# A change to a kernel

A Trainium2 kernel in raw Bass. Each change is traced through the code before it is run; then its result is given, and at the end why.

## The inputs

From the reference program:

~~~python
D_MODEL = 1024
BATCH = 1
SEQ = 512
DEPTH = 2
CHUNK = 64
EPS = 1e-6
HEAD_DIM = 64
H_A = D_MODEL // (2 * HEAD_DIM)
A_PREV_CHUNKS = 8
MAX_REL_DIST = 256
H_B = D_MODEL // (2 * HEAD_DIM)
H_B_KV = H_B // 4
B_WINDOW = 128
B_PREV_CHUNKS = B_WINDOW // CHUNK
ATTN_PROJ = 3 * H_A * HEAD_DIM + H_B * HEAD_DIM + 2 * H_B_KV * HEAD_DIM
D_INNER = 2 * D_MODEL
SSM_HEAD_DIM = 64
SSM_HEADS = D_INNER // SSM_HEAD_DIM
SSM_GROUPS = 4
SSM_STATE = 128
SSM_CONV = 4
SSD_CHUNK = 64
SSM_CONV_CH = D_INNER + 2 * SSM_GROUPS * SSM_STATE
SSM_PROJ = D_INNER + SSM_CONV_CH + SSM_HEADS
D_FF = ((8 * D_MODEL // 3 + 127) // 128) * 128
FFN_CONV = 3
N_A_LAYERS = DEPTH // 2
N_B_LAYERS = DEPTH - N_A_LAYERS
CONV_WIDTH = 31
DIFF_HEADS = 8
DIFF_HEAD_DIM = 64
DIFF_V_DIM = 2 * DIFF_HEAD_DIM
ROT_DIM = DIFF_HEAD_DIM // 4
ROPE_THETA = 500000.0
Q_BLOCK = 128
MEM_TOKENS = 256
MEM_HEADS = 4
MEM_HEAD_DIM = D_MODEL // MEM_HEADS
FFN_HIDDEN = -(-(8 * D_MODEL) // (3 * 256)) * 256
def setup_inputs(seed=0):
    out = dict(first_inputs(seed))
    for name, value in second_inputs(seed + 1).items():
        if name != "x":
            out[name + "_2"] = value
    return out
def setup_inputs(seed=0):
    import zlib
    import numpy as np
    out = dict(_drawn_inputs(seed))
    spreads = {}
    factors = {'q_norm_a': 7.153,
     'k_norm_a': 7.672,
     'q_norm_b': 5.0,
     'k_norm_b': 4.255,
     'ffn_conv_b': 3.245,
     'norm_mix_2': 5.823,
     'norm_mem_2': 8.0,
     'norm_ffn_2': 4.509,
     'norm_final_2': 25.63,
     'conv_b_pw1_2': 8.0,
     'conv_b_dw_2': 4.812,
     'conv_ln_g_2': 4.957,
     'conv_ln_b_2': 8.0,
     'conv_b_pw2_2': 5.491,
     'kv_norm_2': 6.828,
     'diff_lambda_q1_2': 3.634,
     'diff_lambda_k1_2': 7.067,
     'diff_lambda_k2_2': 7.846,
     'diff_subln_g_2': 170.124,
     'sinks': 64.0}
    for name, (base, spread) in spreads.items():
        noise = np.random.default_rng([zlib.crc32(name.encode()), seed]).standard_normal(out[name].shape)
        drawn = base * np.exp(spread * noise) if base else spread * noise
        out[name] = __import__('jax').numpy.asarray(drawn.astype(out[name].dtype))
    for name, factor in factors.items():
        out[name] = (out[name] * factor).astype(out[name].dtype)
    return out
~~~

## The kernel

This version passes the check below. Parts that the changes do not touch are left out, as marked.

~~~python
import math
from contextlib import ExitStack
import numpy as np
import concourse.bass as bass
from concourse import mybir
F32 = mybir.dt.float32
F32R = mybir.dt.float32r
BF16 = mybir.dt.bfloat16
I32 = mybir.dt.int32
ALU = mybir.AluOpType
ACT = mybir.ActivationFunctionType
AX_X = mybir.AxisListType.X
ds = bass.ds
P = 128
# ... lines 15 to 17 left out
NT = S // P
# ... lines 19 to 23 left out
NSTATE = 128
SSMH = 32
M = 256
CONVW = 31
RMS_EPS = 1e-6
LN_EPS = 1e-5
MASKED = -1e30
LAMBDA_INIT = 0.8 - 0.6 * math.exp(-0.3 * 1)
# ... lines 32 to 38 stand in the diff
    ("ffn_in0", 2 * KF, KD), ("ffn_out0", KD, KF),
    ("ssm_in", 41, KD), ("ssm_out", KD, KI),
    ("ffn_in1", 2 * KF, KD), ("ffn_out1", KD, KF),
    ("pw1", 2 * KD, KD), ("mem_kv0", 2 * KD, KD), ("pw2", KD, KD),
    ("mem_q0", KD, KD), ("mem_out0", KD, KD),
    ("glu_in0", 2 * KF, KD), ("glu_out0", KD, KF),
    ("diff_kv", 2 * KD, KD), ("diff_q", KD, KD), ("mem_kv1", 2 * KD, KD), ("diff_out", KD, KD),
    ("mem_q1", KD, KD), ("mem_out1", KD, KD),
# ... lines 47 to 59 left out
NCST = sum(n for _, n in CONSTS)
# ... lines 61 to 65 left out
class Stream:
    def __init__(self, name, chunks, kc, slab0, chunk0):
        self.name, self.chunks, self.kc = name, chunks, kc
# ... lines 69 to 73 left out
    for name, chunks, kc in STREAMS:
# ... lines 75 to 81 left out
def each(eng, n, body, peel=0, tail=0, start=0):
    first = start + peel
# ... lines 84 to 100 left out
    def __init__(self, scores, nk, scale, sink=None, rel=None):
        self.scores, self.nk, self.scale, self.sink, self.rel = scores, nk, scale, sink, rel
# ... lines 103 to 110 left out
def build(nc, A, out, stages=ALL):
# ... lines 112 to 114 left out
    with ExitStack() as ctx:
        sems = {}
        def sem(name):
            if name not in sems:
                sems[name] = ctx.enter_context(nc.semaphore(name))
            return sems[name]
# ... lines 121 to 123 left out
        def sb(name, shape, dt=F32):
            t = nc.alloc_sbuf_tensor_at(name, [shape[0] if shape[0] > 1 else 1] + list(shape[1:]), dt, offset=cursor[0])
            n = int(np.prod(shape[1:])) * (2 if dt == BF16 else 4)
            cursor[0] += (n + 31) // 32 * 32
            high[0] = max(high[0], cursor[0])
            assert cursor[0] <= nc.sbuf_usable_end, (name, cursor[0] - nc.sbuf_usable_end)
            return t
# ... lines 131 to 135 left out
        ident = sb("ident", [P, P])
# ... lines 137 to 157 left out
        a_prob_t = sb("a_prob_t", [P, PROBS, S])
        a_pt_t = sb("a_pt_t", [P, 2, S])
        a_stat = sb("a_stat", [P, 5, 64])
        v_tmp = a_prob_t[:, 0:2, :]
        q_root_t = a_prob_t[:, 2:4, :]
        a_common = cursor[0]
        qk = sb("qk", [P, 13, S])
        v_tok = sb("v_tok", [P, NT, 640])
        alibi_b = sb("alibi_b", [P, 8, 256], BF16)
# ... lines 167 to 173 stand in the diff
        rel_dram = nc.dram_tensor("rel_table", [8, 767], F32)
        cursor[0] = a_common
        m_q = sb("m_q", [P, KD, S])
        m_k = sb("m_k", [P, KD, M])
        m_v = sb("m_v", [P, M // P, D])
        behind_m = cursor[0]
        cursor[0] = x_start
# ... lines 181 to 186 left out
        d_v = sb("d_v", [P, NT, D])
# ... lines 188 to 194 left out
        o_r = sb("o_r", [P, NT * KD])
        o_diag = a_pt_t
# ... lines 197 to 228 left out
        s_xt = sb("s_xt", [P, 2, NT, S])
        s_st = sb("s_st", [P, 2, NT - 1, S])
        s_cb = sb("s_cb", [P, 2, NT, P])
        bank = [ctx.enter_context(nc.psum_tensor(f"bank{i}", [P, 512], F32)) for i in range(8)]
        NORM_BANK = bank[7]
        def col(name, c=0):
            return cols[:, ds(COL[name] + c, 1)] if not isinstance(c, int) else cols[:, COL[name] + c:COL[name] + c + 1]
        w_landed = [sem(f"w_landed{i}") for i in range(SLOTS)]
        w_split = sem("w_split")
        w_half = sem("w_half")
        w_used = sem("w_used")
        chunk_done = sem("chunk_done")
        bank_free = sem("bank_free")
        const_in = sem("const_in")
        x_in = [sem(f"x_in{c}") for c in range(KD)]
        init_done = sem("init_done")
        x_new, x_sq, x_hi, x_lo, x_acc = (sem(n) for n in ("x_new", "x_sq", "x_hi", "x_lo", "x_acc"))
        acc_zero = sem("acc_zero")
        nrm_sum, nrm_root, nrm_ready = (sem(n) for n in ("nrm_sum", "nrm_root", "nrm_ready"))
        dve_step = sem("dve_step")
        f_gate, f_tap, f_conv, f_silu, f_prod, f_hi, f_lo, f_up = (
            sem(n) for n in ("f_gate", "f_tap", "f_conv", "f_silu", "f_prod", "f_hi", "f_lo", "f_up"))
        out_ready, out_done = sem("out_ready"), sem("out_done")
        q_sq, q_sum, q_root, q_rec, q_ready = (sem(n) for n in ("q_sq", "q_sum", "q_root", "q_rec", "q_ready"))
        v_new, v_turned, v_ready = (sem(n) for n in ("v_new", "v_turned", "v_ready"))
        a_score, a_max, a_exp, a_prob, a_turn, a_pt, a_pv, a_oh, a_ol = (
            sem(n) for n in ("a_score", "a_max", "a_exp", "a_prob", "a_turn", "a_pt", "a_pv", "a_oh", "a_ol"))
# ... lines 256 to 273 stand in the diff
                            nk, k0 = (P, 0) if t == 0 else (2 * P, P * (t - 1))
                            vcol = 512 + 64 * half
                            bias = [(ident_b[:], alibi_b[:, h, 256 - nk:256], 0, nk)]
                        qc = pair if pair < 4 else 8 + pair - 4
                        scores = [(qk[lo:hi, qc, t * P:(t + 1) * P], qk[lo:hi, kc, k0:k0 + nk], 0, nk)] + bias
                        u = Unit(scores, nk, 0.125, None if pair < 4 else sink_c[:, h:h + 1],
                                 h if pair < 4 else None)
                        u.pv = [(v_tok[:, k0 // P + kt, vcol:vcol + 64], kt, pair, lo, hi, t)
                                for kt in range(nk // P)]
                        units.append(u)
                groups.append((first, len(units), [pair]))
            return units, groups
        UNITS = {"attn": attn_units()}
        def mem_units():
            units, groups = [], []
            for h in range(KD // 2):
                first = len(units)
                for t in range(NT):
                    scores = [(m_q[:, 2 * h + k, t * P:(t + 1) * P], m_k[:, 2 * h + k, :], 0, M) for k in range(2)]
                    u = Unit(scores, M, 0.0625)
                    u.pv = [(m_v[:, kt, (2 * h + d) * P:(2 * h + d + 1) * P], kt, 2 * h + d, 0, P, t)
                            for d in range(2) for kt in range(M // P)]
                    units.append(u)
                groups.append((first, len(units), [2 * h, 2 * h + 1]))
            return units, groups
        UNITS["mem"] = mem_units()
        def diff_units():
            units, groups = [], []
            for h in range(KD):
                first = len(units)
                for t in range(NT):
                    nk = P * (t + 1)
                    for comp in range(2):
                        lo, hi = 64 * comp, 64 * comp + 64
                        u = Unit([(d_q[lo:hi, h, t * P:(t + 1) * P], d_k[lo:hi, h, 0:nk], 0, nk),
# ... lines 309 to 318 left out
        m_landed, m_half, m_split = sem("m_landed"), sem("m_half"), sem("m_split")
        r_rot, r_t, r_c, r_done = sem("r_rot"), sem("r_t"), sem("r_c"), sem("r_done")
        y_hi, y_lo = sem("y_hi"), sem("y_lo")
        tab_in, tab_pos, tab_red, tab_sin, tab_done = (sem(n) for n in ("tab_in", "tab_pos", "tab_red", "tab_sin", "tab_done"))
        lam_in, lam_sum, lam_exp = sem("lam_in"), sem("lam_sum"), sem("lam_exp")
        o_dia, o_bc = sem("o_dia"), sem("o_bc")
        o_raw, o_sq, o_sum, o_root, o_new = (sem(n) for n in ("o_raw", "o_sq", "o_sum", "o_root", "o_new"))
        c_gate, c_sig, c_new, c_dia, c_pe, c_step, c_out = (
            sem(n) for n in ("c_gate", "c_sig", "c_new", "c_dia", "c_pe", "c_step", "c_out"))
        c_msum, c_mrow, c_cent, c_csq, c_cacc, c_norm, c_silu = (
            sem(n) for n in ("c_msum", "c_mrow", "c_cent", "c_csq", "c_cacc", "c_norm", "c_silu"))
        s_tap, s_conv, s_xbc_done, s_v, s_e, s_tp, s_tokd, s_eld = (
            sem(n) for n in ("s_tap", "s_conv", "s_xbc_done", "s_v", "s_e", "s_tp", "s_tokd", "s_eld"))
        s_turn, s_copied, s_cbp, s_cbd, s_xw_d, s_xd_d, s_u, s_state = (
            sem(n) for n in ("s_turn", "s_copied", "s_cbp", "s_cbd", "s_xw_d", "s_xd_d", "s_u", "s_state"))
        s_bc, s_exp, s_mask, s_dec, s_cp, s_m, s_y, s_yb, s_yz, s_sq, s_sum, s_root, s_yn = (
            sem(n) for n in ("s_bc", "s_exp", "s_mask", "s_dec", "s_cp", "s_m", "s_y", "s_yb", "s_yz", "s_sq", "s_sum",
                             "s_root", "s_yn"))
        s_yh, s_yl, s_e0, s_zd = sem("s_yh"), sem("s_yl"), sem("s_e0"), sem("s_zd")
        s_split, s_rec = sem("s_split"), sem("s_rec")
        block = ctx.enter_context(nc.Block())
        @block.sync
        def _(sp):
            def load_stream(st):
                w = A["w_" + st.name]
                def turn(i, chunks):
                    for j in range(chunks):
                        k = 0
                        for t, nb in enumerate(st.slabs):
                            o = j * st.per + t
                            slot = (st.slab0 + o) % SLOTS
                            sp.wait_ge(w_split, st.slab0 + o + 1 + i * 4 * st.per)
                            src = w[ds(4 * i + j, 1), :, k * P:(k + nb) * P] if not isinstance(i, int) \
                                else w[4 * i + j:4 * i + j + 1, :, k * P:(k + nb) * P]
                            sp.dma_start(w_raw[:, slot, 0:nb * P], src.rearrange("a p n -> (a p) n")) \
                                .then_inc(w_landed[slot], 16)
                            k += nb
# ... lines 356 to 363 left out
        def _(pool):
            pool.memset(ident[:], 0.0).then_inc(init_done, 1)
# ... lines 366 to 371 left out
            if "attn" in stages:
                pool.memset(flip[:], 0.0).then_inc(flip_done, 1)
# ... lines 374 to 376 left out
            def split_stream(st, first=None):
                def turn(i, chunks, between=None):
                    for j in range(chunks):
                        for t, nb in enumerate(st.slabs):
                            o = j * st.per + t
                            if between is not None and o == SLOTS:
                                between()
                            s = st.slab0 + o
                            slot = s % SLOTS
                            n = slice(0, nb * P)
                            pool.wait_ge(w_half, s + 1 + i * 4 * st.per)
                            pool.tensor_tensor(w_lo[:, slot, n], w_raw[:, slot, n], w_hi[:, slot, n].bitcast(F32),
                                               ALU.subtract).then_inc(w_split, 1)
# ... lines 390 to 405 left out
            def ssm_weights():
                pool.wait_ge(s_tokd, 2)
                for g in range(NGRP):
# ... lines 409 to 413 left out
                    pool.tensor_tensor(xw, x[:, 0:NT - 1], by_head(s_tok[:, 2], g, NT - 1), ALU.mult).then_inc(s_xw_d, 1)
                    pool.wait_ge(s_xw_d, g + 1)
                    pool.tensor_tensor(x, x, by_head(s_tok[:, 0], g, NT), ALU.mult).then_inc(s_xd_d, 1)
# ... lines 417 to 420 left out
        def _(pe):
# ... lines 422 to 424 left out
            def gemm(st, hi, lo, n, ready, after=None, peel=0, tail=0, start=0, stop=None, after_i=None):
                def chunk(c, j, i):
# ... lines 427 to 429 left out
                    for t, nb in enumerate(st.slabs):
                        slot = (st.slab0 + j * st.per + t) % SLOTS
                        pe.wait_ge(w_split, SLOTS + st.slab0 + c * st.per + t + 1)
                        for q in range(nb):
# ... lines 434 to 437 left out
                            last = k == st.kc - 1
                            pe.matmul(b, wh, hi[:, k, 0:n], start=(k == 0), stop=False)
                            pe.matmul(b, wh, lo[:, k, 0:n], start=False, stop=False)
                            mm = pe.matmul(b, wl, hi[:, k, 0:n], start=False, stop=last)
                            k += 1
                        mm.then_inc(w_used, 1)
                    if after is not None:
                        after(c, j)
                    if after_i is not None:
                        after_i(c, j, i)
                each(pe, stop or st.chunks, chunk, peel, tail, start)
            def v_turn(src, v, new, n, bnk):
                pe.wait_ge(bank_free, new)
                pe.wait_ge(v_ready, v + 1)
                for t in range(n // P):
                    mm = pe.transpose(bnk[:, t * P:(t + 1) * P], src[:, t * P:(t + 1) * P], ident[:])
# ... lines 454 to 504 stand in the diff
            def attn():
                st = ST["attn_in"]
                def fin(c):
                    if isinstance(c, int) and c >= 13:
                        v_turn(v_tmp[:, c % 2, :], c - 13, BANKS + st.chunk0 + c + 1, S, bank[5 + c % 2])
                        return
                    pe.wait_ge(q_sq, c + 1)
# ... lines 512 to 516 left out
                def after(c, j):
                    first_sum(c, j)
                    if isinstance(c, int) and c == 0:
                        pe.wait_ge(cst_ready, 4)
# ... lines 521 to 532 left out
                gemm(ST["attn_out"], oh, ol, S, lambda k: pe.wait_ge(a_ol, k + 1))
            vt, au, at, ag, ap = [0], [0], [0], [0], [0]
# ... lines 535 to 544 left out
            def mem(l):
# ... lines 546 to 548 left out
                g0 = ag[0]
                attention(*UNITS["mem"])
                gemm(ST[f"mem_out{l}"], oh, ol, S, lambda k: pe.wait_ge(a_ol, g0 + k + 1))
            def diff():
# ... lines 553 to 577 left out
                g0 = ag[0]
                def out(g):
                    pe.wait_ge(o_sq, g + 1)
                    for t in range(NT):
                        mm = pe.matmul(NORM_BANK[:, NT * g + t:NT * g + t + 1], sq[:, g % 2, t * P:(t + 1) * P],
                                       ones[:, 0:1], start=True, stop=True, skip_group_check=True)
                    mm.then_inc(o_sum, 1)
# ... lines 585 to 592 left out
                gemm(ST["diff_out"], oh, ol, S, lambda k: pe.wait_ge(a_ol, g0 + k + 1))
            def conf():
                st = ST["pw1"]
                def conv(p, q):
# ... lines 597 to 599 left out
                    for n in range(CPE):
                        mm = pe.matmul(bank[5 + q][:], c_diag[:, q, n, :], c_u[:, q, n:n + S],
                                       start=(n == 0), stop=(n == CPE - 1))
                    mm.then_inc(c_pe, 1)
# ... lines 604 to 620 left out
                gemm(ST["pw2"], oh, ol, S, lambda k: pe.wait_ge(a_ol, c_ol[0] + k + 1))
                ag[0] += KD
            c_ol = ag
            def ssm():
                st = ST["ssm_in"]
                acs_of = lambda c: slice(c * P, (c + 1) * P)
                def after(c, j):
                    first_sum(c, j)
                    if isinstance(c, int) and c == 3:
# ... lines 630 to 634 left out
                        pe.matmul(bank[4][:, 3 * P:4 * P], ones[0:32, :], s_dt[:, 2, 0:P], start=True, stop=True,
                                  skip_group_check=True).then_inc(s_tp, 1)
                gemm(st, xh, xl, S, x_ready(KD * nrm[0]), after, peel=4)
                pe.wait_ge(s_xbc_done, 24)
                def prepare(g, r):
                    if r < 4:
# ... lines 641 to 646 left out
                        for t in range(NT):
                            mm = pe.transpose(b[:, acs_of(t)], s_xbc[:, 8 + 4 * g + r, acs_of(t)], ident[:])
                        mm.then_inc(s_turn, 1)
# ... lines 650 to 652 left out
                    for t in range(NT):
                        mm = pe.matmul(bank[4][:, acs_of(t)], s_xbc[:, g, acs_of(t)], s_xbc[:, 4 + g, acs_of(t)],
                                       start=True, stop=True, skip_group_check=True)
                    mm.then_inc(s_cbp, 1)
                    pe.wait_ge(s_copied, 5 * g + 3)
                    for t in range(NT):
                        mm = pe.transpose(bank[5][:, acs_of(t)], s_xbc[:, g, acs_of(t)], ident[:])
                    mm.then_inc(s_turn, 1)
                def inflow(g):
# ... lines 662 to 664 left out
                    for t in range(NT - 1):
                        mm = pe.matmul(bank[4 + t][:], s_xbc[:, g, acs_of(t)], s_st[:, g % 2, t, :], start=True, stop=True)
                    mm.then_inc(s_u, 1)
# ... lines 668 to 673 left out
                pe.wait_ge(bank_free, BANKS + st.chunk0 + st.chunks)
                for n in range(SSMH + 7):
# ... lines 676 to 683 left out
                    if 0 <= k < SSMH:
                        pe.wait_ge(s_exp, k + 1)
                        pe.matmul(bank[k % 2][:], ident_b[:], masks_b[:, 2:3, :].broadcast_to([P, NT, P]),
                                  start=False, stop=True, skip_group_check=True).then_inc(s_mask, 1)
                    k = n - 2
                    if 0 <= k < SSMH:
                        g, f = k // 8, k // 2
                        lo = 64 * (k % 2)
# ... lines 692 to 700 left out
                        for t in range(NT):
                            mm = pe.matmul(y[:, acs_of(t)], s_xt[:, g % 2, t, h], s_dk[:, k % 3, acs_of(t)],
                                           start=True, stop=(t == 0), skip_group_check=True)
                            if t:
                                mm = pe.matmul(y[:, acs_of(t)], s_st[:, g % 2, t - 1, h], s_ea[:, k % 3, acs_of(t)],
                                               start=False, stop=True, skip_group_check=True)
                        mm.then_inc(s_y, 1)
# ... lines 708 to 713 left out
                    if n % 2 == 0 and 0 <= f < KI:
# ... lines 715 to 717 left out
                        pe.matmul(NORM_BANK[:], ones[:], sq[:, f % 2, :], start=(f % 4 == 0), stop=(f % 4 == 3),
                                  skip_group_check=True).then_inc(s_sum, 1)
# ... lines 720 to 753 left out
        def _(dve):
            nrm = [0]
            steps = [0]
# ... lines 757 to 775 left out
            def residual(st, gain, bias=None):
                zero_acc()
                k0 = KD * nrm[0]
                def chunk(c, j, i):
                    b = bank[(st.chunk0 + j) % BANKS]
                    dve.wait_ge(w_used, SLOTS + st.slab0 + (c + 1) * st.per)
                    if bias is None:
                        dve.tensor_tensor(xt_(c), b[:], xt_(c), ALU.add).then_inc(bank_free, 1)
                    else:
                        dve.scalar_tensor_tensor(xt_(c), b[:], col(bias, c), xt_(c), ALU.add, ALU.add).then_inc(bank_free, 1)
# ... lines 786 to 789 left out
            def step(ins):
                ins.then_inc(dve_step, 1)
                steps[0] += 1
                dve.wait_ge(dve_step, steps[0])
            def attention(units, groups, peers=1, out=None, lam=None):
                U = len(units)
                u0, t0, g0 = au[0], at[0], ag[0]
                ends = {last: (g, chunks) for g, (_, last, chunks) in enumerate(groups)}
                nch = len(groups[0][2])
                for s_ in range(U + 6):
                    for lag, do in out or ():
                        if s_ - lag in ends:
                            do(ends[s_ - lag][0])
# ... lines 803 to 809 stand in the diff
                        else:
                            step(dve.tensor_scalar(a_stat[:, 0, cs], a_stat[:, 0, cs], u.scale, u.sink,
# ... lines 812 to 818 stand in the diff
                        if u.sink is not None:
                            step(dve.tensor_tensor(a_stat[:, 2, cs], a_stat[:, 2, cs], a_stat[:, 3, cs], ALU.add))
                        step(dve.reciprocal(a_stat[:, 4, cs], a_stat[:, 2, cs]))
                        pr = a_prob_t[:, r % PROBS, 0:u.nk]
                        if peers == 1:
                            dve.tensor_scalar(pr, pr, a_stat[:, 4, cs], None, ALU.mult).then_inc(a_prob, 1)
                        elif r % 2 == 0:
                            step(dve.tensor_scalar(pr, pr, a_stat[:, 4, cs], None, ALU.mult))
                        else:
                            step(dve.tensor_scalar(a_stat[:, 4, cs], a_stat[:, 4, cs], lam, None, ALU.mult))
# ... lines 829 to 836 stand in the diff
                                              ALU.subtract).then_inc(a_ol, 1)
                au[0] += U
                at[0] += U // peers
                ag[0] += len(groups) * nch
            au, at, ag = [0], [0], [0]
            vt = [0]
            def row(t, c):
# ... lines 844 to 884 left out
            def diff(s):
# ... lines 886 to 905 left out
                dve.tensor_reduce(lam_e[:, 0:2], lam_t, AX_X, ALU.add).then_inc(lam_sum, 1)
# ... lines 907 to 927 left out
                def raw(g):
                    dve.wait_ge(a_pv, a_pv0 + NT * (g + 1))
                    dve.tensor_copy(d_q[:, g, :], bank[5 + g % 2][:]).then_inc(o_raw, 1)
                def diagonal(g):
# ... lines 932 to 934 left out
                    dve.tensor_tensor(o_diag[:, g % 2, :].rearrange("p (a n) -> p a n", n=P),
                                      ident[:].unsqueeze(1).broadcast_to([P, NT, P]), r, ALU.mult).then_inc(o_dia, 1)
# ... lines 937 to 940 left out
                def lower(g):
                    dve.wait_ge(a_oh, g0 + g + 1)
                    dve.scalar_tensor_tensor(ol[:, g, :], d_q[:, g, :], 1.0 - LAMBDA_INIT, oh[:, g, :].bitcast(F32),
                                             ALU.mult, ALU.subtract).then_inc(a_ol, 1)
                a_pv0, g0 = at[0], ag[0]
# ... lines 946 to 962 left out
            def ssm(s):
# ... lines 964 to 966 left out
                def softplus_and_sums():
# ... lines 968 to 985 left out
                    for c in range(NT):
                        cs = slice(c * P, (c + 1) * P)
                        ins = dve.tensor_tensor_scan(s_acs[:, cs], ones[0:32, :], t(4)[:, cs], 0.0, ALU.mult, ALU.add)
                        step(ins)
                    last = s_acs.rearrange("p (a n) -> p a n", a=NT)[:, :, P - 1:P]
                    dve.tensor_tensor(t(2)[:, 0:P].rearrange("p (a n) -> p a n", a=NT),
                                      ident[0:32, 0:32].unsqueeze(1).broadcast_to([32, NT, 32]),
                                      last.broadcast_to([32, NT, 32]), ALU.mult).then_inc(s_e0, 1)
# ... lines 994 to 1028 left out
                def state(g, n):
                    dve.wait_ge(s_u, g + 1)
                    st_ = s_st[:, g % 2]
                    if n == 0:
                        dve.tensor_copy(st_[:, 0, :], bank[4][:]).then_inc(s_state, 1)
# ... lines 1034 to 1038 left out
                    dve.tensor_tensor(st_[:, n, :], bank[4 + n][:], st_[:, n, :], ALU.add).then_inc(s_state, 1)
# ... lines 1040 to 1093 left out
            def conf(s):
# ... lines 1095 to 1111 left out
                with dve.Fori(0, KD // 2) as i:
# ... lines 1113 to 1118 left out
                    for n in range(nst):
                        for q in range(2):
                            p, tap = 2 * i + q, CPE + n
                            w, src, y = col("dw_w", CONVW * p + tap), c_u[:, q, tap:tap + S], row(c_y, p)
                            if n == 0:
                                dve.tensor_scalar(y, src, w, col("dw_b", p), ALU.mult, ALU.add).then_inc(c_step, 1)
                            else:
                                dve.wait_ge(c_step, k0 + 2 * n + q - 1)
                                dve.scalar_tensor_tensor(y, src, w, y, ALU.mult, ALU.add).then_inc(c_step, 1)
# ... lines 1128 to 1154 left out
                def low(c):
                    dve.wait_ge(a_oh, ag[0] + c + 1)
                    dve.tensor_tensor(ol[:, c, :], c_s[:, c % 2, :], oh[:, c, :].bitcast(F32), ALU.subtract)\
                        .then_inc(a_ol, 1)
# ... lines 1159 to 1205 left out
            def ffn(si, so, s, conv):
                norm_recip()
                st = ST[si]
                if conv:
                    dve.memset(f_g[:, 0:2], 0.0).then_inc(dve_step, 1)
                    steps[0] += 1
                    dve.wait_ge(dve_step, steps[0])
# ... lines 1213 to 1255 left out
            dve.tensor_copy(ident_b[:], ident[:]).then_inc(cst_ready, 1)
# ... lines 1257 to 1261 left out
            if set(stages) & {"attn", "diff", "ssm"}:
                dve.wait_ge(cst_in, 16)
                dve.tensor_copy(masks_b[:], cst[:, 0:3 * P].rearrange("p (a n) -> p a n", a=3)).then_inc(cst_ready, 1)
                dve.tensor_copy(head_ones[:], cst[:, 3 * P:4 * P]).then_inc(cst_ready, 1)
                dve.tensor_copy(alibi_b[:], cst[:, 4 * P:].rearrange("p (a n) -> p a n", a=8)).then_inc(cst_ready, 1)
                dve.wait_ge(cst_ready, 4)
# ... lines 1268 to 1290 left out
        def _(act):
# ... lines 1292 to 1298 left out
            def prepare_x(ready, k0, gain):
                def chunk(c, j, i):
# ... lines 1301 to 1303 left out
                    act.activation(xh_(c), xt_(c), ACT.Copy, scale=col(gain, c)).then_inc(x_hi, 1)
                return chunk
            def half(s, slot, rounds):
                act.wait_ge(w_landed[slot], 16 * rounds)
                act.wait_ge(w_used, s + 1)
                act.activation(w_hi[:, slot, :], w_raw[:, slot, :], ACT.Copy).then_inc(w_half, 1)
            def next_half(st, j, i):
                for t in range(st.per):
# ... lines 1312 to 1314 left out
                    half(o + 4 * st.per * i, o % SLOTS, o // SLOTS + 1 + i * st.per)
            def residual(st, gain):
# ... lines 1317 to 1322 left out
                each(act, KD, chunk, peel=KD if st.slab0 + st.chunks * st.per == SLABS else 0)
            def norm_root(k=None):
                nrm[0] += 1
                act.wait_ge(nrm_sum, nrm[0])
                act.activation(root, NORM_BANK[:], ACT.Sqrt, scale=1.0 / D, bias=eps[:, 0:1]).then_inc(nrm_root, 1)
            def attention(units, groups, peers=1, out=None, oh_lag=4):
                U = len(units)
                u0, t0, g0 = au[0], at[0], ag[0]
                ends = {last: (g, chunks) for g, (_, last, chunks) in enumerate(groups)}
                nch = len(groups[0][2])
                for s_ in range(U + 6):
                    for lag, do in out or ():
                        if s_ - lag in ends:
                            do(ends[s_ - lag][0])
                    if s_ < U:
                        u, cs = units[s_], slice(s_, s_ + 1)
                        act.wait_ge(a_max, u0 + s_ + 1)
                        if s_ >= PROBS:
# ... lines 1341 to 1361 stand in the diff
                            act.activation(oh[:, ch, :], bank[5 + ch % 2][:], ACT.Copy).then_inc(a_oh, 1)
                au[0] += U
                at[0] += U // peers
                ag[0] += len(groups) * nch
            au, at, ag = [0], [0], [0]
            a_aux = sem("a_aux")
            vt = [0]
            def row(t, c):
                return t[:, c, :] if isinstance(c, int) else t[:, ds(c, 1), :].rearrange("p a n -> p (a n)")
            def value(dst, v, vc, j, n):
                act.wait_ge(v_turned, v + 1)
                act.activation(dst[:, :, ds(vc * P, P)], bank[5 + j % 2][:, 0:n].rearrange("p (a n) -> p a n", n=P),
                               ACT.Copy).then_inc(v_ready, 1)
            def mem_kv(l, before):
# ... lines 1376 to 1381 left out
                act.activation(m_hi[:], m_in[:], ACT.Copy).then_inc(m_half, 1)
# ... lines 1383 to 1395 left out
            def diff(s):
# ... lines 1397 to 1406 left out
                act.activation(lam_e[:, 2:4], lam_e[:, 0:2], ACT.Exp).then_inc(lam_exp, 1)
# ... lines 1408 to 1419 left out
                for c in range(KD):
                    act.activation(xh[:, c, :], xt[:, c, :], ACT.Copy, scale=col("norm_mix2_1", c)).then_inc(y_hi, 1)
                each(act, KD, lambda c, j, i: next_half(q, j, i))
                chunk = mem_kv(1, q.slab0 + KD)
                def square(g):
                    act.wait_ge(o_raw, g + 1)
                    act.activation(sq[:, g % 2, :], d_q[:, g, :], ACT.Square).then_inc(o_sq, 1)
                def upper(g):
                    act.wait_ge(o_new, g + 1)
                    act.activation(oh[:, g, :], d_q[:, g, :], ACT.Copy, scale=1.0 - LAMBDA_INIT)\
                        .then_inc(a_oh, 1)
                attention(*UNITS["diff"], peers=2, out=((5, square),))
                act.wait_ge(o_sum, KD)
                act.activation(o_r[:], NORM_BANK[:, 0:NT * KD], ACT.Sqrt, scale=1.0 / P, bias=eps[:, 1:2]).then_inc(o_root, 1)
                for c in range(2 * KD):
                    chunk(c)
                    if c < KD:
                        upper(c)
                residual(ST["diff_out"], GAIN[nxt[s]])
            def ssm(s):
# ... lines 1440 to 1445 stand in the diff
                    next_half(st, j, i)
                    if isinstance(c, int) and c == 0:
                        act.wait_ge(s_e0, 1)
                        act.activation(t(1), t(1), ACT.Exp, scale=-1.0).then_inc(s_e, 1)
                        act.wait_ge(s_e0, 2)
                        for c in range(NT):
                            cs = slice(c * P, (c + 1) * P)
                            act.activation(t(1)[:, cs], s_acs[:, cs], ACT.Exp, scale=-1.0,
                                           bias=s_acs[:, (c + 1) * P - 1:(c + 1) * P]).then_inc(s_e, 1)
                        act.activation(s_acs_h[:], s_acs, ACT.Copy).then_inc(s_split, 1)
                        act.activation(s_one[:], ident[0:32, 0:32], ACT.Copy).then_inc(s_split, 1)
# ... lines 1457 to 1459 left out
                    act.activation(y, s_pad[:, 3:S + 3], ACT.Identity, scale=col("ssm_cw", 4 * q + 3),
                                   bias=col("ssm_cb", q)).then_inc(s_tap, 1)
# ... lines 1462 to 1471 left out
                act.activation(s_el[:].rearrange("p a n -> p (a n)"), bank[4][:, 3 * P:4 * P], ACT.Exp).then_inc(s_eld, 1)
# ... lines 1473 to 1485 left out
                for n in range(SSMH + 14 + 4):
                    if n < SSMH:
# ... lines 1488 to 1490 left out
                        act.activation(s_ea[:, n % 3, :], bank[n % 2][:], ACT.Exp).then_inc(s_exp, 1)
                    k = n - 1
                    if 0 <= k < SSMH:
# ... lines 1494 to 1496 left out
                        for t in range(NT):
                            cs = slice(t * P, (t + 1) * P)
                            ins = act.activation(s_dk[:, k % 3, cs], bank[k % 2][:, cs], ACT.Exp,
                                                 bias=s_tok[:, 1, t, k:k + 1])
# ... lines 1501 to 1510 left out
                    for g in range(NGRP):
# ... lines 1512 to 1518 left out
                        if 0 <= q < 4:
                            f = 4 * g + q
                            act.wait_ge(s_yn, f + 1)
                            act.activation(yh[:, f, :], s_xbc[:, 8 + f, :], ACT.Copy).then_inc(s_yh, 1)
                residual(ST["ssm_out"], GAIN[nxt[s]])
            def conf(s):
# ... lines 1525 to 1531 left out
                def turn(i):
                    for j in range(4):
                        next_half(st, j, i)
                    for q in range(2):
                        p = 2 * i + q
                        act.wait_ge(bank_free, BANKS + st.chunk0 + 2 * p + 2)
                        act.activation(c_g[:, q, :], c_g[:, q, :], ACT.Sigmoid, bias=col("pw1_b", 2 * p + 1))\
                            .then_inc(c_sig, 1)
                    for q in range(2):
                        diag(2 * i + q, q)
                turn(0)
                with act.Fori(1, KD // 2) as i:
                    turn(i)
# ... lines 1545 to 1548 left out
                act.activation(c_mean[:], NORM_BANK[:], ACT.Copy, scale=1.0 / D).then_inc(c_mrow, 1)
# ... lines 1550 to 1557 left out
                act.activation(c_mean[:], NORM_BANK[:], ACT.Sqrt, scale=1.0 / D, bias=eps[:, 1:2]).then_inc(c_mrow, 1)
                for c in range(KD):
                    act.wait_ge(c_norm, c + 1)
                    if c >= 2:
                        act.wait_ge(a_ol, ag[0] + c - 1)
                    act.activation(c_s[:, c % 2, :], c_y[:, c, :], ACT.Silu, scale=col("ln_g", c), bias=col("ln_b", c))\
                        .then_inc(c_silu, 1)
                    act.wait_ge(c_silu, c + 1)
                    act.activation(oh[:, c, :], c_s[:, c % 2, :], ACT.Copy).then_inc(a_oh, 1)
                    chunk(KD + c)
                ag[0] += KD
                residual(ST["pw2"], GAIN[nxt[s]])
            def load_rel(h, after):
# ... lines 1571 to 1577 stand in the diff
                act.wait_ge(rel_ready, 1)
                act.dma_start(rel_dram[:, :], rel_row[:]).then_inc(rel_out, 16)
                def fin(c, j):
                    if isinstance(c, int) and c >= 13:
                        v = c - 13
                        act.wait_ge(v_turned, v + 1)
                        dst = v_tok[:, :, 512:640] if v == 0 else v_tok[:, :, (v - 1) * P:v * P]
                        act.activation(dst, bank[5 + c % 2][:].rearrange("p (a n) -> p a n", a=NT), ACT.Copy)\
# ... lines 1586 to 1590 left out
                    act.activation(q_root_t[:, j % 2, :], bank[5 + j % 2][:], ACT.Sqrt, scale=1.0 / 64,
                                   bias=eps[:, 0:1]).then_inc(q_root, 1)
# ... lines 1593 to 1597 left out
                        if not isinstance(c, int) or c >= 2:
                            act.wait_ge(q_sum, c - 1)
                        act.activation(sq[:, j % 2, :], qk[:, ds(c, 1), :].rearrange("p a n -> p (a n)"),
                                       ACT.Square).then_inc(q_sq, 1)
                    next_half(st, j, i)
                    if j == 3 or (isinstance(c, int) and c == 17):
                        fin(c, j)
                each(act, 18, chunk, peel=4, tail=6)
# ... lines 1606 to 1613 stand in the diff
                norm_root()
                f0 = ffns[0]
                ffns[0] += KF
                with act.Fori(0, KF // 2) as i:
                    for jj in range(2):
                        p = i * 2 + jj
                        act.wait_ge(bank_free, BANKS + ST[si].chunk0 + 2 * p + 1)
                        next_half(ST[si], 2 * jj, i)
                        if conv:
                            act.activation(f_y[:], f_g[:, 2:S + 2], ACT.Identity, bias=col(conv[1], p),
# ... lines 1624 to 1629 left out
                        act.activation(hh[:, ds(p, 1), :].rearrange("p a n -> p (a n)"), f_h[:], ACT.Copy)\
# ... lines 1631 to 1643 left out
            half(0, 0, 1)
            each(act, KD, prepare_x(lambda c: act.wait_ge(x_in[c], 16), 0, GAIN[stages[0]]), peel=KD)
            for t in range(1, min(SLOTS, SLABS)):
                half(t, t, 1)
# ... lines 1648 to 1702 left out
def layout(I):
# ... lines 1704 to 1745 left out
    pair = lambda v: np.concatenate([v, v])[:, None]
# ... lines 1747 to 1779 left out
~~~

## The check

Each version is built for the chip and then run in the instruction-level simulator with its race detector on. The run must end, and the outputs must be finite and agree with the reference within bounds. A version can fail by a data race, a semaphore race, a deadlock, NaN or inf, wrong values, a read of memory that it has not written, or a refusal by the build. The simulator fills memory that was never written with NaN and refuses most reads of bytes that still belong to an earlier tile.

## Change 1, to the kernel above

~~~diff
--- before.py
+++ after.py
@@ -32,7 +32,6 @@
 BANKS = 4
 SLOTS = 4
 SLAB = 8
-PROB_LAG, TURN_LAG = 1, 3
 PROBS = 4
 STREAMS = [
     ("attn_in", 18, KD), ("attn_out", KD, KD),
@@ -167,7 +166,7 @@
         head_ones = sb("head_ones", [P, P])
         sink_c = sb("sink_c", [P, 8])
         flip = sb("flip", [P, P])
-        rel = sb("rel", [P, 2, 640])
+        rel = sb("rel", [P, 4, 640])
         cursor[0] = arena
         rel_row = sb("rel_row", [8, 767])
         cst = sb("cst", [P, NCST])
@@ -256,18 +255,22 @@
         cst_in, cst_ready, rel_in, rel_ready, rel_out = (
             sem(n) for n in ("cst_in", "cst_ready", "rel_in", "rel_ready", "rel_out"))
         sink_in, flip_done = sem("sink_in"), sem("flip_done")
-        rel_buf = [sem("rel_buf0"), sem("rel_buf1")]
+        rel_buf = [sem(f"rel_buf{h}") for h in range(4)]
+        def score_bank(n, peers):
+            return bank[((0, 1, 2, 7) if peers == 1 else (0, 1, 2, 4))[n % 4]]
+        def turned_bank(k, peers):
+            return bank[3 + k % 2 if peers == 1 else 3]
         def attn_units():
             units, turns, groups = [], [], []
             for pair in range(8):
                 first = len(units)
-                for half in range(2):
-                    lo, hi = 64 * half, 64 * half + 64
-                    for t in range(NT):
+                for t in range(NT):
+                    for half in range(2):
+                        lo, hi = 64 * half, 64 * half + 64
                         if pair < 4:
                             h, kc, nk, k0 = 2 * pair + half, 4 + pair, P * (t + 1), 0
                             vcol = h * 64
-                            bias = [(flip[:], rel[:, h % 2, 512 - P * t:640], 0, nk),
+                            bias = [(flip[:], rel[:, h % 4, 512 - P * t:640], 0, nk),
                                     (ident_b[:], masks_b[:, 0, :], nk - P, P)]
                         else:
                             h, kc = 4 * half + pair - 4, 12
@@ -454,51 +457,62 @@
                 mm.then_inc(v_turned, 1)
             def attention(units, groups, peers=1, out=None):
                 U = len(units)
-                u0, t0, g0, p0 = au[0], at[0], ag[0], ap[0]
-                group_of = {first: (g, chunks) for g, (first, _, chunks) in enumerate(groups)}
+                u0, t0, g0 = au[0], at[0], ag[0]
+                group_of = {first: g for g, (first, _, _) in enumerate(groups)}
                 nch = len(groups[0][2])
                 ends = {last: g for g, (_, last, _) in enumerate(groups)}
-                for st_ in range(U + TURN_LAG + 1 if out is None else U + 7):
-                    if out is not None and st_ - 6 in ends:
-                        out(ends[st_ - 6])
-                    if st_ < U:
-                        u = units[st_]
-                        b = bank[st_ % 3]
-                        if st_ >= 3:
-                            pe.wait_ge(a_exp, u0 + st_ - 2)
-                        if u.rel is not None and st_ % NT == 0:
-                            pe.wait_ge(rel_buf[u.rel % 2], 16 * (u.rel // 2 + 1))
-                        for n, (l, r, c0, w) in enumerate(u.scores):
-                            mm = pe.matmul(b[:, c0:c0 + w], l, r, start=(n == 0), stop=(n == len(u.scores) - 1),
+                def score(m):
+                    pair = (2 * m, 2 * m + 1)
+                    if m >= 2:
+                        pe.wait_ge(a_exp, u0 + 2 * m - 2)
+                    for k in range(len(units[pair[0]].scores)):
+                        for n in pair:
+                            u = units[n]
+                            if u.rel is not None and n % 8 < 2 and k == 1:
+                                pe.wait_ge(rel_buf[u.rel % 4], 16 * (u.rel // 4 + 1))
+                            l, r, c0, w = u.scores[k]
+                            last = k == len(u.scores) - 1
+                            mm = pe.matmul(score_bank(n, peers)[:, c0:c0 + w], l, r, start=(k == 0), stop=last,
                                            skip_group_check=True)
-                        mm.then_inc(a_score, 1)
-                    r = st_ - TURN_LAG
-                    if 0 <= r < U and (r + 1) % peers == 0:
-                        u, k = units[r], r // peers
+                            if last:
+                                mm.then_inc(a_score, 1)
+                def turn(m):
+                    for r in ((2 * m, 2 * m + 1) if peers == 1 else (2 * m + 1,)):
+                        k = r // peers
                         src = a_prob_t[:, (r - peers + 1) % PROBS, :]
                         pe.wait_ge(a_prob, t0 + k + 1)
-                        if k >= 2:
-                            pe.wait_ge(a_pt, t0 + k - 1)
-                        for kt in range(u.nk // P):
-                            mm = pe.transpose(bank[3 + k % 2][:, kt * P:(kt + 1) * P], src[:, kt * P:(kt + 1) * P],
-                                              ident[:])
+                        if k >= 3 - peers:
+                            pe.wait_ge(a_pt, t0 + k - 2 + peers)
+                        for kt in range(units[r].nk // P):
+                            mm = pe.transpose(turned_bank(k, peers)[:, kt * P:(kt + 1) * P],
+                                              src[:, kt * P:(kt + 1) * P], ident[:])
                         mm.then_inc(a_turn, 1)
-                    r = st_ - TURN_LAG - 1
-                    if 0 <= r < U and (r + 1) % peers == 0:
-                        u, k = units[r], r // peers
-                        pe.wait_ge(a_pt, t0 + k + 1)
-                        first = r - peers + 1
-                        if first in group_of:
-                            g, chunks = group_of[first]
-                            held = g * nch + nch - 2
-                            if held > 0:
-                                pe.wait_ge(a_ol, g0 + held) if out is None else pe.wait_ge(o_raw, held)
-                        nk = u.nk // P
-                        for v, kt, ch, lo, hi, t in u.pv:
-                            mm = pe.matmul(bank[5 + ch % 2][lo:hi, t * P:(t + 1) * P], v,
-                                           a_pt_t[:, k % 2, kt * P:(kt + 1) * P], start=(kt == 0),
-                                           stop=(kt == nk - 1), skip_group_check=True)
-                        mm.then_inc(a_pv, 1)
+                def outputs(m):
+                    rs = (2 * m, 2 * m + 1) if peers == 1 else (2 * m + 1,)
+                    if 2 * m in group_of:
+                        held = group_of[2 * m] * nch + nch - 2
+                        if held > 0:
+                            pe.wait_ge(a_ol, g0 + held) if out is None else pe.wait_ge(o_raw, held)
+                    pe.wait_ge(a_pt, t0 + rs[-1] // peers + 1)
+                    steps = [(r, x) for r in rs for x in units[r].pv]
+                    if nch == 1 and peers == 1:
+                        steps = [(r, x) for both in zip(*(units[r].pv for r in rs)) for r, x in zip(rs, both)]
+                    for r, (v, kt, ch, lo, hi, t) in steps:
+                        nk = units[r].nk // P
+                        mm = pe.matmul(bank[5 + ch % 2][lo:hi, t * P:(t + 1) * P], v,
+                                       a_pt_t[:, r // peers % 2, kt * P:(kt + 1) * P], start=(kt == 0),
+                                       stop=(kt == nk - 1), skip_group_check=True)
+                        if (kt, ch) == (units[r].pv[-1][1], units[r].pv[-1][2]):
+                            mm.then_inc(a_pv, 1)
+                for m in range(U // 2 + (2 if out is None else 3)):
+                    if m < U // 2:
+                        score(m)
+                    if out is not None and 2 * m - 6 in ends:
+                        out(ends[2 * m - 6])
+                    if 0 <= m - 2 < U // 2:
+                        outputs(m - 2)
+                    if 0 <= m - 1 < U // 2:
+                        turn(m - 1)
                 au[0] += U
                 at[0] += U // peers
                 ag[0] += len(groups) * nch
@@ -803,7 +817,7 @@
                     if s_ < U:
                         u, cs = units[s_], slice(s_, s_ + 1)
                         dve.wait_ge(a_score, u0 + s_ + 1)
-                        step(dve.reduce_max(a_stat[:, 0, cs], bank[s_ % 3][:, 0:u.nk], AX_X))
+                        step(dve.reduce_max(a_stat[:, 0, cs], score_bank(s_, peers)[:, 0:u.nk], AX_X))
                         if u.sink is None:
                             dve.tensor_scalar(a_stat[:, 1, cs], a_stat[:, 0, cs], -u.scale, None, ALU.mult)\
                                 .then_inc(a_max, 1)
@@ -812,7 +826,7 @@
                                                    ALU.mult, ALU.max))
                             dve.tensor_scalar(a_stat[:, 1, cs], a_stat[:, 0, cs], -1.0, None, ALU.mult)\
                                 .then_inc(a_max, 1)
-                    r = s_ - PROB_LAG
+                    r = s_ - 1
                     if 0 <= r < U:
                         u, cs = units[r], slice(r, r + 1)
                         dve.wait_ge(a_exp, u0 + r + 1)
@@ -829,8 +843,8 @@
                             first = a_prob_t[:, (r - 1) % PROBS, 0:u.nk]
                             dve.scalar_tensor_tensor(first, pr, a_stat[:, 4, cs], first, ALU.mult, ALU.add)\
                                 .then_inc(a_prob, 1)
-                    if s_ - TURN_LAG - 1 in ends and out is None:
-                        g, chunks = ends[s_ - TURN_LAG - 1]
+                    if s_ - 4 in ends and out is None:
+                        g, chunks = ends[s_ - 4]
                         for n, ch in enumerate(chunks):
                             dve.wait_ge(a_oh, g0 + g * nch + n + 1)
                             dve.tensor_tensor(ol[:, ch, :], bank[5 + ch % 2][:], oh[:, ch, :].bitcast(F32),
@@ -1341,21 +1355,20 @@
                             act.wait_ge(a_turn, t0 + (s_ - PROBS) // peers + 1)
                         if u.sink is not None:
                             act.activation(a_stat[:, 3, cs], u.sink, ACT.Exp, bias=a_stat[:, 1, cs]).then_inc(a_aux, 1)
-                        act.activation(a_prob_t[:, s_ % PROBS, 0:u.nk], bank[s_ % 3][:, 0:u.nk], ACT.Exp,
+                        act.activation(a_prob_t[:, s_ % PROBS, 0:u.nk], score_bank(s_, peers)[:, 0:u.nk], ACT.Exp,
                                        bias=a_stat[:, 1, cs], scale=u.scale, accum_out=a_stat[:, 2, cs])\
                             .then_inc(a_exp, 1)
-                        if u.rel is not None and s_ % NT == NT - 1 and u.rel + 2 < 8:
-                            load_rel(u.rel + 2, u0 + s_ + 1)
-                    r = s_ - TURN_LAG
-                    if 0 <= r < U and (r + 1) % peers == 0:
+                        if u.rel is not None and s_ % 8 >= 6 and u.rel + 4 < 8:
+                            load_rel(u.rel + 4, u0 + s_ + 1)
+                    for r in (() if s_ % 2 == 0 or not 0 <= s_ - 2 < U else (s_ - 3, s_ - 2) if peers == 1 else (s_ - 2,)):
                         u, k = units[r], r // peers
                         act.wait_ge(a_turn, t0 + k + 1)
                         if k >= 2:
                             act.wait_ge(a_pv, t0 + k - 1)
-                        act.activation(a_pt_t[:, k % 2, 0:u.nk], bank[3 + k % 2][:, 0:u.nk], ACT.Copy)\
+                        act.activation(a_pt_t[:, k % 2, 0:u.nk], turned_bank(k, peers)[:, 0:u.nk], ACT.Copy)\
                             .then_inc(a_pt, 1)
-                    if s_ - TURN_LAG - 1 in ends and out is None:
-                        g, chunks = ends[s_ - TURN_LAG - 1]
+                    if s_ - 4 in ends and out is None:
+                        g, chunks = ends[s_ - 4]
                         last = groups[g][1]
                         act.wait_ge(a_pv, t0 + last // peers)
                         for ch in chunks:
@@ -1440,6 +1453,7 @@
                 st = ST["ssm_in"]
                 norm_root()
                 t = lambda n: s_dt[:, n, :]
+                act.wait_ge(cst_ready, 4)
                 act.activation(t(5)[:, 0:1], col("ssm_alog")[0:32], ACT.Exp).then_inc(s_e, 1)
                 def taps(c, j, i):
                     act.wait_ge(bank_free, BANKS + st.chunk0 + c + 1)
@@ -1571,7 +1585,7 @@
                 if after is not None:
                     act.wait_ge(a_score, after)
                 src = bass.AP(rel_dram, h * 767, [[1, P], [1, 640]])
-                act.dma_start(rel[:, h % 2, :], src).then_inc(rel_buf[h % 2], 16)
+                act.dma_start(rel[:, h % 4, :], src).then_inc(rel_buf[h % 4], 16)
             def attn(s):
                 st = ST["attn_in"]
                 norm_root()
@@ -1606,8 +1620,8 @@
                 vt[0] += 5
                 act.wait_ge(rel_out, 16)
                 act.wait_ge(sink_in, 16)
-                load_rel(0, None)
-                load_rel(1, None)
+                for h in range(4):
+                    load_rel(h, None)
                 attention(*UNITS["attn"])
                 residual(ST["attn_out"], GAIN[nxt[s]])
             def ffn(si, so, s, conv):
~~~

### Trace

1. Hunks in order.
 - `PROB_LAG, TURN_LAG` are removed.
 - `rel` grows from 2 to 4 slots (+5,120 bytes per partition), `rel_buf` from 2 to 4 semaphores.
 - `score_bank` gives banks 0,1,2,7 (peers 1) or 0,1,2,4 (peers 2). `turned_bank` gives 3/4, or 3 alone.
 - `attn_units` now orders t outside half, with `rel[:, h % 4]`.
 - PE attention is rewritten in pairs: `score`, `turn`, `outputs`, and a new main loop.
 - DVE: `score_bank`, and literal lags 1 and 4.
 - ACT: `score_bank`, reload at `s_ % 8 >= 6`, copies in pairs on odd `s_`, lag 4.
 - ACT in ssm gains `act.wait_ge(cst_ready, 4)`.
 - `load_rel` uses `h % 4`; four initial loads.

2. Does `rel` fit and alias safely? From `a_common` the visible attention tensors are qk 26,624, v_tok 10,240, alibi_b 4,096, head_ones 512, sink_c 32, flip 512 and rel 10,240. Lines between the arena start and the end are left out, so no total can be formed. The visible ffn tensor sizes suggest other stages are larger. `m_q`, `m_k`, `m_v` reuse the first 32,768 of these bytes, below `rel`, only in a later stage, after PE has passed the attention waits.

3. Are rel slots reloaded too early? For pair 0, units 0..7 alternate h=0 and h=1. ACT at s_=6 issues `load_rel(4, u0 + 7)`, which waits `a_score` ≥ u0+7, so unit 6, the last reader of slot 0, has finished. s_=7 does the same for slot 1 with u0+8. PE waits `16 * (u.rel // 4 + 1)`: 16 for h=0..3, 32 for h=4..7. The wait sits at k==1, where the flip/rel operand is first read. Each slot has its own semaphore, and its second load follows PE's use of the first.

4. Score banks at peers 1. `score(m)` for m≥2 waits `a_exp` ≥ u0+2m-2. At m=2 this is 2, so units 0 and 1, the former holders of banks 0 and 1, are exhausted; at m=3 it is 4, freeing 2 and 7. DVE's `reduce_max` precedes each exponential through `a_max`. Does bank 7 meet `NORM_BANK`? ACT reads it in `norm_root()` before its later `q_sq` increments, and PE waits on those before the scores. Residual sums come after the outputs are consumed. That closes.

5. Two PE row groups in a pair: qk rows 0-63 and 64-127 target different banks. In `outputs`, halves write partitions 0-63 and 64-127 of one bank. The Trainium skill's PSUM page makes accumulation groups in different quadrants independent, so the interleaved starts do not erase each other. Each unit's final kt carries `a_pv`, in order r then r+1. For mem, `(kt, ch)` equal to the last pv entry occurs once, at the end of the unit.

6. Peers 1 pipeline, deadlock check. Loop m=2: score(2) needs a_exp 2; outputs(0) needs a_pt 2, given by ACT at s_=3 after turn(0) in loop 1; turn(1) needs a_prob 3 and 4, and a_pt 1 and 2. DVE reaches r=3 at s_=4 after a_score 5, which score(2) gives. ACT at s_=7 needs a_turn 4, given by turn(1). Final: loop m=U/2+1 runs outputs(U/2-1), and ACT copies U-2 and U-1 at s_=U+1. Every output is formed when `out is None`.

7. Group handover, nch=2: `held` = 2g, so outputs at the first pair of group g wait for both earlier chunks in `ol`. DVE and ACT reach that at s_=last+4, which needs scores through unit last+4. score(last/2+2) is issued before outputs(last/2) in the same loop. No cycle.

8. Peers 2. For diff, each h appends 4 × 2 = 8 units, so U=64 over KD=8 groups. turn(m) with k=m≥1 waits `a_pt` ≥ t0+k, so single bank 3 is drained before reuse. Outputs for group g at pair 4g wait `o_raw` ≥ g-1, which covers the bank's prior holder g-2.

9. Are all `out` calls made? The loop is `for m in range(U // 2 + (2 if out is None else 3))`, so with U=64, m runs 0..34. The call is `if out is not None and 2 * m - 6 in ends`. The append lines for diff are left out, but ACT uses the same map with `s_ - 5` over `range(U + 6)`, whose top value is 64, fitting last = 8, 16, ..., 64 as in the printed attn builder. First call: 2m-6=8, m=7, out(0). Middle: 32, m=19, out(3). Seventh: 56, m=31, out(6). Eighth: 64 needs m=35, but m ends at 34, where 2m-6 is 62.

10. Did the old loop reach it? It ran `range(U + 7)`, so st_=70 gave st_-6=64 and called out(7). The new loop drops that call. Could the key differ? A last of 63 would be odd and never match `2 * m - 6`, losing every call instead.

11. Who needs it? `out(g)` ends with `mm.then_inc(o_sum, 1)`, the only printed increment of `o_sum`. ACT after attention executes `act.wait_ge(o_sum, KD)`, needing 8; the count stops at 7. ACT stays there before `o_root`, the `chunk` calls and `upper`, so `a_oh` and then `a_ol` for diff never come. PE's `diff_out` gemm waits `a_ol`. PE's lines 585 to 592 are left out; nothing printed suggests another `o_sum` increment, and the old count was already complete at 8.

12. Does an earlier call stall? out(0) at m=7 waits o_sq 1, from ACT at s_=13; that needs scores through unit 12, issued at m=6, and raw(0) from outputs(3) at loop 5. Those proceed.

13. `act.wait_ge(cst_ready, 4)` in ssm: DVE raises it by one for ident_b and three for masks, head_ones and alibi when ssm is a stage. It is reached.

14. Weighing: the space total and bank 4's earlier use in diff are partly unseen, and nothing printed makes either fail. The missing eighth `out` is certain on every schedule, and leaves ACT waiting for `o_sum` 8 for ever. The forecast is a hang in the diff stage.

Verdict before the run: it deadlocks (chance of passing: 4 in 100).

### Result

The version deadlocked.

~~~text
DeadlockException: Deadlock detected!
simulate(): machine quiescent with 23 timeline(s) still parked — deadlock:
  core 0 I-15351: parked on SemWait { wait: SyncWait { sync_type: semaphore, id: 189, ant_name: Some("o_root"), wait_mode: sem_ge_imm, wait_value: Some(1), wait_reg: None }, receive_overhead_ns: 7 }
  core 0 I-19932: parked on SemWait { wait: SyncWait { sync_type: semaphore, id: 188, ant_name: Some("o_sum"), wait_mode: sem_ge_imm, wait_value: Some(8), wait_reg: None }, receive_overhead_ns: 8 }
  core 0 I-20732: parked on SemWait { wait: SyncWait { sync_type: semaphore, id: 104, ant_name: Some("w_split"), wait_mode: sem_ge_reg, wait_value: None, wait_reg: Some("SP_tmp_1161") }, receive_overhead_ns: 0 }
[cut]
~~~

## Trying a fix

Steps 9 to 11 found this fault: I-19932 is parked on o_sum at 8, ACT's `act.wait_ge(o_sum, KD)`, and I-15351 on o_root at 1, which ACT raises next. The rest is cut. The loop bound must include m=35, where `out(7)` falls due.

~~~diff
--- before.py
+++ after.py
@@ -505,5 +505,5 @@
                         if (kt, ch) == (units[r].pv[-1][1], units[r].pv[-1][2]):
                             mm.then_inc(a_pv, 1)
-                for m in range(U // 2 + (2 if out is None else 3)):
+                for m in range(U // 2 + (2 if out is None else 4)):
                     if m < U // 2:
                         score(m)
~~~

With U=64, m=35 makes `2 * m - 6` equal 64, so the eighth `out` raises `o_sum` to 8. It waits for `o_sq` 8, which ACT's `square` gives at s_=69, inside `range(U + 6)`. At m=35 the guards skip `score`, `outputs` and `turn`, and no space is added. The remaining risk is a fault in the diff lines left out, or in a later stage that the deadlock hid; neither is indicated by the printed code. Chance of passing: 88 in 100.

The patched version passed the check.

The run confirms that the deadlock is gone and that nothing hidden behind it fails the check; the patched version was not run on a chip. The patch cures the fault: it restores the missing call and adds one trip whose other guards are all false. No overlap and no part of the change is given up. The sentence "The rest is cut" was not exact: the message prints a third line, I-20732 on `w_split`, with a register of SP. That wait follows from the same fault, since ACT, held at `o_sum`, issues no further `half`, and `w_split` stops rising. Only the other 20 of the 23 are cut.

## Why change 1 failed

The rule is in the code: the increments issued must reach the count that a wait asks for, and each `out` call supplies just one. Before the change, `range(U + 7)` ran to 70, where `st_ - 6` is the last key, so all eight calls were made. A chip would hang too, since the Trainium skill's page on hangs names unsatisfiable semaphore waits as a cause; not run on one.

The trace in hindsight. The forecast of a hang was right. Steps 9 to 11 decided it. Recounted, their numbers hold. Step 6 is incomplete at s_=7: besides `a_turn` 4 for the exponential, the copies there need `a_turn` 5 and 6, which turn(2) gives in loop 3.

Step 2 is false in "The visible ffn tensor sizes suggest other stages are larger": no ffn allocation is among the printed `sb` lines, so no such size was available. Step 9 rested on left-out append lines of `diff_units`, and step 11 on left-out lines of PE; the parked `o_sum` wait, together with the pass of the patched version, which only adds m = 35, bears out both.

Step 4 says "That closes" for bank 7 on the strength of `q_sq` waits, which are printed only for the attn stage; the mem stage also scores into bank 7, and its lines before the scores are left out. The pass of the patched version settles, for build and simulator, the open doubts about space for `rel`, about bank 7 in the mem stage and about bank 4 in the differential stage. No second fault showed.

To carry over. When the step, the bound or a lag of a pipelined loop is changed, recompute the last trip at which each lagged call fires, with the final key put into its condition, and compare the number of calls with the count that the consumer waits for.
